# A change to a kernel

A Trainium2 kernel in Tile. Each change is traced through the code before it is run; then its result is given, and at the end why.

## The inputs

From the reference program:

~~~python
D_MODEL = 1024
BATCH = 1
SEQ = 256
DEPTH = 1
HEAD_DIM = 64
N_HEADS_A = 8
DILATED_PATTERNS = ((128, 1), (512, 4), (2048, 16))
N_HEADS_B = 4
DIFF_V_DIM = 2 * HEAD_DIM
WIDTH_A = N_HEADS_A * HEAD_DIM
WIDTH_B = N_HEADS_B * DIFF_V_DIM
N_ALIBI_HEADS = N_HEADS_A + N_HEADS_B
ALIBI_IDX_A = (0, 1, 3, 4, 6, 7, 9, 10)
ALIBI_IDX_B = (2, 5, 8, 11)
IN_SIZES = (WIDTH_A, WIDTH_A, WIDTH_A,
            N_HEADS_B * 2 * HEAD_DIM, N_HEADS_B * 2 * HEAD_DIM, WIDTH_B,
            D_MODEL, D_MODEL)
IN_TOTAL = sum(IN_SIZES)
Q_BLOCK = 128
MASK_VALUE = -1e30
N_EXPERTS = 32
TOP_K = 4
D_EXPERT = D_MODEL
SWIGLU_ALPHA = 1.702
SWIGLU_LIMIT = 7.0
MOE_BLOCK = 256
LN_EPS = 1e-5
SUBLN_EPS = 1e-5
DEEPNORM_ALPHA = (2.0 * DEPTH) ** 0.25
DEEPNORM_BETA = (8.0 * DEPTH) ** -0.25
kernel_name = "hybrid_dilated_diffattn_moe_encoder"
_drawn_inputs = setup_inputs
def setup_inputs(seed: int = 0) -> dict:
    key = jax.random.key(seed)
    ks = jax.random.split(key, 24)
    f32 = jnp.float32
    def nrm(k, shape, scale):
        return jax.random.normal(k, shape, f32) * scale
    col_scale = np.ones((IN_TOTAL,), np.float32)
    offs = np.concatenate([[0], np.cumsum(IN_SIZES)])
    col_scale[offs[2]:offs[3]] = DEEPNORM_BETA
    col_scale[offs[5]:offs[6]] = DEEPNORM_BETA
    return {
        "x": jax.random.normal(ks[0], (BATCH, SEQ, D_MODEL), f32),
        "w_in": nrm(ks[1], (DEPTH, D_MODEL, IN_TOTAL), D_MODEL ** -0.5) * jnp.asarray(col_scale),
        "b_in": nrm(ks[2], (DEPTH, IN_TOTAL), 0.01),
        "lambda_q1": nrm(ks[3], (DEPTH, HEAD_DIM), 0.1),
        "lambda_k1": nrm(ks[4], (DEPTH, HEAD_DIM), 0.1),
        "lambda_q2": nrm(ks[5], (DEPTH, HEAD_DIM), 0.1),
        "lambda_k2": nrm(ks[6], (DEPTH, HEAD_DIM), 0.1),
        "subln_g": 1.0 + nrm(ks[7], (DEPTH, DIFF_V_DIM), 0.02),
        "w_proj_a": nrm(ks[8], (DEPTH, WIDTH_A, D_MODEL), WIDTH_A ** -0.5),
        "w_proj_b": nrm(ks[9], (DEPTH, WIDTH_B, D_MODEL), WIDTH_B ** -0.5),
        "w_out": nrm(ks[10], (DEPTH, D_MODEL, D_MODEL), D_MODEL ** -0.5 * DEEPNORM_BETA),
        "b_out": nrm(ks[11], (DEPTH, D_MODEL), 0.01),
        "ln1_g": 1.0 + nrm(ks[12], (DEPTH, D_MODEL), 0.02),
        "ln1_b": nrm(ks[13], (DEPTH, D_MODEL), 0.02),
        "w_router": nrm(ks[14], (DEPTH, D_MODEL, N_EXPERTS), D_MODEL ** -0.5),
        "b_router": nrm(ks[15], (DEPTH, N_EXPERTS), 0.01),
        "w_up": nrm(ks[16], (DEPTH, N_EXPERTS, D_MODEL, 2 * D_EXPERT), D_MODEL ** -0.5),
        "b_up": nrm(ks[17], (DEPTH, N_EXPERTS, 2 * D_EXPERT), 0.01),
        "w_down": nrm(ks[18], (DEPTH, N_EXPERTS, D_EXPERT, D_MODEL), D_EXPERT ** -0.5 * DEEPNORM_BETA),
        "b_down": nrm(ks[19], (DEPTH, N_EXPERTS, D_MODEL), 0.01),
        "ln2_g": 1.0 + nrm(ks[20], (DEPTH, D_MODEL), 0.02),
        "ln2_b": nrm(ks[21], (DEPTH, D_MODEL), 0.02),
    }
def setup_inputs(seed=0):
    import zlib
    import numpy as np
    out = dict(_drawn_inputs(seed))
    spreads = {}
    factors = {'lambda_q1': 4.454,
     'lambda_k1': 3.542,
     'lambda_q2': 41.794,
     'subln_g': 6.367,
     'b_out': 4.079,
     'b_router': 4.124,
     'b_up': 8.0,
     'b_down': 8.0,
     'ln2_g': 8.695,
     'ln2_b': 8.113}
    for name, (base, spread) in spreads.items():
        noise = np.random.default_rng([zlib.crc32(name.encode()), seed]).standard_normal(out[name].shape)
        drawn = base * np.exp(spread * noise) if base else spread * noise
        out[name] = __import__('jax').numpy.asarray(drawn.astype(out[name].dtype))
    for name, factor in factors.items():
        out[name] = (out[name] * factor).astype(out[name].dtype)
    return out
~~~

## The kernel

This version passes the check below. Parts that the changes do not touch are left out, as marked.

~~~python
import math
from contextlib import ExitStack
import numpy as np
import concourse.bass as bass
import concourse.tile as tile
from concourse import mybir
from concourse._compat import with_exitstack
F32 = mybir.dt.float32
F32R = mybir.dt.float32r
BF16 = mybir.dt.bfloat16
I32 = mybir.dt.int32
AF = mybir.ActivationFunctionType
ALU = mybir.AluOpType
PSUM = bass.MemoryType.PSUM
DRAM = bass.MemoryType.DRAM
P = 128
D = 1024
T = 256
NT = T // P
KD = D // P
NE = 32
TOPK = 4
CAP = 64
HD = 64
FE = 1024
ALPHA = 2.0 ** 0.25
LAM0 = 0.8 - 0.6 * math.exp(0.0)
EPS = 1e-5
LIMIT = 7.0
SWA = 1.702
BIG = 3.0e38
SLOPES = (2.0 ** (-8.0 * np.arange(1, 13) / 12.0)).astype(np.float32)
IDX_A = (0, 1, 3, 4, 6, 7, 9, 10)
IDX_B = (2, 5, 8, 11)
C_ID, C_TRI, C_IO, C_DIST, C_NLC = 0, 128, 256, 384, 896
C_SEL = 1408
C_ALL = 1440
def constants():
    c = np.zeros((P, C_ALL), np.float32)
    p = np.arange(P)
    c[:, C_ID:C_ID + P] = np.eye(P)
    c[:, C_TRI:C_TRI + P] = (p[:, None] < p[None, :])
    c[:, C_IO:C_IO + P] = (p % CAP + 1)[None, :]
    c[:, C_SEL:] = (p[:, None] % NE == np.arange(NE)[None, :])
    t = np.arange(T)
    d = np.abs(t[:, None] - t[None, :])
    n = (d <= 64).astype(int) + (d % 4 == 0) + (d % 16 == 0)
    nlc = np.where(n > 0, -np.log(np.maximum(n, 1)), 1e30)
    for tt in range(NT):
        c[:, C_DIST + tt * T:C_DIST + (tt + 1) * T] = d[tt * P:(tt + 1) * P]
        c[:, C_NLC + tt * T:C_NLC + (tt + 1) * T] = nlc[tt * P:(tt + 1) * P]
    return c
def bcast(ap, n, inner):
    return bass.AP(tensor=ap.tensor, offset=ap.offset, ap=[[0, n], [1, inner]])
@with_exitstack
def encoder(ctx, tc, x, xt, w_mix, b_in, lam, b_out, ln1b, cols, b_r, w_ex, b_up, b_dn,
            cst, out):
    nc = tc.nc
    V, S, G, PE = nc.vector, nc.scalar, nc.gpsimd, nc.tensor
    big = ctx.enter_context(tc.tile_pool(name="big", bufs=1))
    const = ctx.enter_context(tc.tile_pool(name="const", bufs=1))
    small = ctx.enter_context(tc.tile_pool(name="small", bufs=2))
    moe = ctx.enter_context(tc.tile_pool(name="moe", bufs=1))
    SLOTS = ("a0", "qa", "qb", "tab", "v", "pt", "p", "gbc", "oa", "ob", "ga", "bup", "gb", "s0", "s1", "s2", "w0", "w1",
             "x0", "x1")
    def slot(n, dt=F32):
        return big.tile([P, 2048], dt, name=f"r_{n}", tag=f"r_{n}")
    def part(t, lo, n, a):
        return t[:, lo:lo + n].rearrange("p (a b) -> p a b", a=a)
    ident = const.tile([P, P], F32, name="ident")
    io1 = const.tile([P, P], F32, name="io1")
    ones = const.tile([P, P], F32, name="ones")
    V.memset(ones, 1.0)
    epsc = const.tile([P, 1], F32, name="epsc")
    V.memset(epsc, EPS)
    sel = const.tile([3 * NE, NE], BF16, name="sel")
    bupp = const.tile([3 * NE, 2 * FE], BF16, name="bupp")
    x1 = const.tile([P, NT, D], F32, name="x1")
    posm = const.tile([P, NT, NE], F32, name="posm")
    gat = const.tile([P, NT, NE], F32, name="gat")
    gatT = const.tile([NE + 1, NT, P], F32, name="gatT")
    cnti = const.tile([P, NE + 1], I32, name="cnti")
    here = {}
    stream = [("g", 0), ("u", 0)]
    for e in range(NE):
        stream += [(("g", e + 1), ("d", e), ("u", e + 1)), (("d", e),)][e == NE - 1]
    stream = [(b, e, m) for b, e in stream for m in range(4)]
    def load():
        n = len(here)
        b, e, m = stream[n]
        r = slot(SLOTS[n % len(SLOTS)])
        here[b, e, m] = part(r, 0, 2048, 2)
        c = 1024 if n == len(stream) - 1 else 2048
        for i in range(0, 2048, c):
            nc.sync.dma_start(r[:, i:i + c], w_ex[e, 4 * "gud".index(b) + m, :, i:i + c])
    def weights(b, e):
        while (b, e, 3) not in here:
            load()
        return lambda k: here[b, e, k // 2][:, k % 2]
    with ExitStack() as c1:
        c1.enter_context(tc.manual_schedule())
        psm = c1.enter_context(tc.tile_pool(name="psm", bufs=4, space=PSUM))
        pss = c1.enter_context(tc.tile_pool(name="pss", bufs=1, space=PSUM))
        pst = c1.enter_context(tc.tile_pool(name="pst", bufs=2, space=PSUM))
        xraw = x1.rearrange("p a (c t) -> p (a c) t", t=T)
        xtv = xt.rearrange("(k p) t -> p k t", p=P)
        sl = [slot(n) for n in ("s0", "s1", "s2")]
        slabs = {}
        def load_slab(n, c=2048):
            slabs[n] = sl[n % 3]
            for i in range(0, 2048, c):
                nc.sync.dma_start(slabs[n][:, i:i + c], w_mix[n, :, i:i + c])
# ... lines 113 to 117 left out
        bcol = const.tile([P, 73], F32, name="bcol")
        S.dma_start(bcol, cols[:, 0:73])
        load_slab(1)
        v = part(slot("v"), 0, 2048, NT)
        tb = slot("tab")
        dist, nlc, vbc = (part(tb, a, b, NT) for a, b in ((0, 512), (512, 512), (1024, 1024)))
        nc.sync.dma_start(vbc[:, 0], bcast(b_in[1024:1536], P, 512))
        load_slab(2)
        xs2 = [part(slot(n, F32R), 0, 2048, 4) for n in ("x0", "x1")]
        xhl = [xs2[k // 4][:, k % 4] for k in range(KD)]
        nbq = const.tile([P, 41], F32, name="nbq")
        V.tensor_scalar(nbq, bcol[:, :41], -0.125, None, op0=ALU.mult)
        g08 = const.tile([P, 1], F32, name="g08")
        V.tensor_scalar(g08, bcol[:, 40:41], 1.0 - LAM0, None, op0=ALU.mult)
        ws = [slot("w0", F32R), slot("w1", F32R)]
        pieces_in = {}
        def split(n):
# ... lines 135 to 148 left out
        def at(n, f, *a):
            hooks.setdefault(n, []).append((f, a))
        def next_piece(n):
            for f, a in hooks.pop(n - 1, ()):
                f(*a)
            if n + 3 < 28 * 4:
                split(n + 3)
            return pieces_in.pop(n)
# ... lines 157 to 169 left out
        def products_t(os, n, data, ks, last):
            for i, k in enumerate(ks):
                w = next_piece(n + i)
                for tt in range(NT):
                    h, l = data(k, tt)
                    PE.matmul(os[tt], h, w[:, :512], start=k == 0, stop=False)
                    PE.matmul(os[tt], h, w[:, 512:], start=False, stop=False)
                    PE.matmul(os[tt], l, w[:, :512], start=False, stop=k == last)
        def products_q(o, w, i, tt):
            for a in range(2):
                k = 2 * i + a
                (h, l), wh, wl = merged(k, tt), w[:, a * 256:(a + 1) * 256], w[:, 512 + a * 256:512 + (a + 1) * 256]
                PE.matmul(o, h, wh, start=k == 0, stop=False)
                PE.matmul(o, h, wl, start=False, stop=False)
                PE.matmul(o, l, wh, start=False, stop=k == KD - 1)
        def banks():
            return [psm.tile([P, 512], F32, name="pt", tag="mm") for _ in range(2)]
        qk = [part(slot(n), 0, 2048, 8) for n in ("qa", "qb")]
        gates = [part(slot(n), 0, 2048, NT) for n in ("ga", "gb")]
        gbc = slot("gbc")
        def x_of(k, tt):
            return xhl[k][:, tt * P:(tt + 1) * P], xhl[k][:, T + tt * P:T + (tt + 1) * P]
        def unit(n):
            b, c, u = n // 6, n // 2 % 3, n % 2
            pt = banks()
            if n >= 12 or c == 0:
                products_t(pt, 4 * n, x_of, range(KD), KD - 1)
            else:
                products_f(pt, 4 * n)
            for i in range(2):
                if n >= 12:
                    f = (n - 12) * 256
                    g = gates[f // 1024][:, i, f % 1024:f % 1024 + 512]
                    V.tensor_add(g, pt[i], gbc[:, f:f + 512])
                    if n >= 16:
                        S.activation(g, g, AF.Sigmoid)
                elif c == 0:
                    V.tensor_add(v[:, i, b * 512:b * 512 + 512], pt[i], vbc[:, b])
                else:
                    f = 12 * b + 4 * (c - 1) + 2 * u + i
                    o = qk[b][:, 4 * (c - 1) + 2 * u + i]
                    S.activation(o, pt[i][:, :T], AF.Identity, bias=(bcol if c == 2 else nbq)[:, f:f + 1], scale=1.0)
                    V.tensor_add(o, pt[i][:, T:], o)
        rp, rt = slot("p"), slot("pt")
        ps_ = [part(rp, i * 512, 512, NT) for i in range(4)]
        pTs = [part(rt, i * 512, 512, NT) for i in range(2)]
        tabs_ = [part(rt, 1024 + i * 512, 512, NT) for i in range(2)]
        count = {}
        def turn(name, ts):
            count[name] = count.get(name, -1) + 1
            return ts[count[name] % len(ts)]
        oT = [part(slot(n, F32R), 0, 2048, 8) for n in ("oa", "ob")]
        ob = moe.tile([P, 4, T], F32, name="ob", tag="y")
        def table(head, masked):
            t = turn("tab", tabs_)
            if masked:
                S.activation(t, dist, AF.Copy, scale=float(SLOPES[head]))
                G.tensor_add(t, t, nlc)
            else:
                S.activation(t, dist, AF.Copy, scale=float(SLOPES[head]))
            return t
        def softmaxes(b, c, tabs):
            sc = pss.tile([P, 2, NT, T], F32, name="sc")
# ... lines 233 to 236 left out
            nm = small.tile([P, 4], F32, name="nm")
            z = small.tile([P, 4], F32, name="z")
            ps = []
            for j in range(2):
                p = turn("p", ps_)
                for tt in range(NT):
                    i = 2 * j + tt
                    s = moe.tile([P, T], F32, name="s", tag=("gc", "sg", "at", "y2")[i])
# ... lines 245 to 248 left out
            rz = small.tile([P, 4], F32, name="rz")
            V.reciprocal(rz, z)
            held[b, c] = ps, rz
        held = {}
        def transposed(p, e):
            tp = pst.tile([P, NT, T], F32, name="pt", tag="tp")
            for st in range(NT):
                for tt in range(NT):
                    PE.transpose(tp[:, st, tt * P:(tt + 1) * P], p[:, tt, st * P:(st + 1) * P], ident)
            t = turn("pT", pTs)
            (S.copy if e is S else V.tensor_copy)(t, tp)
            return t
        def scaled_a(hp):
            ps, rz = held[0, hp]
            for j in range(2):
                V.tensor_scalar(ps[j][:, 0], ps[j][:, 0], rz[:, 2 * j:2 * j + 1], None, op0=ALU.mult)
                S.activation(ps[j][:, 1], ps[j][:, 1], AF.Copy, scale=rz[:, 2 * j + 1:2 * j + 2])
        def turned_a(hp):
            held[0, hp] = [transposed(p, e) for p, e in zip(held[0, hp][0], (S, V))]
        def values_a(hp):
            pts = held.pop((0, hp))
            pv = psm.tile([P, 512], F32, name="pv", tag="mm")[:, :T]
            for st in range(NT):
                for j in range(2):
                    c = (2 * hp + j) * HD
                    PE.matmul(pv[j * HD:(j + 1) * HD], v[:, st, c:c + HD], pts[j][:, st], start=st == 0,
                              stop=st == NT - 1)
            S.copy(oT[0][:, hp], pv)
            V.tensor_sub(oT[0][:, 4 + hp], pv, oT[0][:, hp].bitcast(F32))
        def scaled_b(h):
            (p1, p2), rz = held[1, h]
            nl2 = small.tile([P, 2], F32, name="nl2")
            V.tensor_scalar(nl2, rz[:, 2:4], nlam, None, op0=ALU.mult)
            for tt in range(NT):
                S.activation(p2[:, tt], p2[:, tt], AF.Copy, scale=nl2[:, tt:tt + 1])
                V.scalar_tensor_tensor(p1[:, tt], p1[:, tt], rz[:, tt:tt + 1], p2[:, tt], op0=ALU.mult, op1=ALU.add)
        def turned_b(h):
            held[1, h] = transposed(held[1, h][0][0], S)
        def values_b(h):
            dT = held.pop((1, h))
            pv = psm.tile([P, 512], F32, name="pv", tag="mm")[:, :T]
            c = 512 + h * P
            for st in range(NT):
                PE.matmul(pv, v[:, st, c:c + P], dT[:, st], start=st == 0, stop=st == NT - 1)
            S.copy(ob[:, h], pv)
        def squares_b():
            sq = part(rp, 0, 1024, 4)
            ms = pst.tile([P, 512], F32, name="pt", tag="tp")
            for h in range(4):
                S.activation(sq[:, h], ob[:, h], AF.Square)
                for tt in range(NT):
                    i = 2 * h + tt
                    PE.matmul(ms[:, i:i + 1], sq[:, h, tt * P:(tt + 1) * P], ones[:, 0:1], start=True, stop=True)
            S.activation(rq, ms[:, 0:8], AF.Sqrt, bias=epsc, scale=1.0 / P)
            V.reciprocal(rq, rq)
        def subln_b():
            rb = pss.tile([P, 8, P], F32, name="sc")
            for i in range(8):
                PE.matmul(rb[:, i], rq[:, i:i + 1].to_broadcast([P, P]), ident, start=True, stop=True)
            for h in range(4):
                V.scalar_tensor_tensor(ob[:, h], ob[:, h], g08, rb[:, 2 * h:2 * h + 2].rearrange("p a b -> p (a b)"),
                                       op0=ALU.mult, op1=ALU.mult)
            S.copy(oT[1][:, 0:4], ob)
            V.tensor_sub(oT[1][:, 4:8], ob, oT[1][:, 0:4].bitcast(F32))
        rq = small.tile([P, 8], F32, name="rq")
        lamt = moe.tile([P, 4, HD], F32, name="lamt", tag="oh", bufs=2)
        wr = moe.tile([P, KD, NE], F32, name="wr", tag="ot", bufs=2)
        trif = moe.tile([P, P], F32, name="trif", tag="ot", bufs=2)
        brr = small.tile([1, NE], F32, name="brr")
        def small_loads():
            nc.sync.dma_start(tb[:, 0:1024], cst[:, C_DIST:C_DIST + 1024])
            nc.sync.dma_start(ident, cst[:, C_ID:C_ID + P])
            nc.sync.dma_start(vbc[:, 1], bcast(b_in[2560:3072], P, 512))
            nc.sync.dma_start(lamt.rearrange("p a b -> p (a b)"), bcast(lam, P, 4 * HD))
        def more_loads():
            nc.sync.dma_start(wr.rearrange("p a b -> p (a b)"), cols[:, 73:73 + KD * NE])
            nc.sync.dma_start(brr, b_r[None, :])
            nc.sync.dma_start(trif, cst[:, C_TRI:C_TRI + P])
            nc.sync.dma_start(io1, cst[:, C_IO:C_IO + P])
            nc.sync.dma_start(sums, cst[:, C_SEL:])
            nc.sync.dma_start(bo, bcast(b_out, P, D))
        def x_loads():
            for tt in range(NT):
                nc.sync.dma_start(xs[:, tt], x[tt * P:(tt + 1) * P])
            nc.sync.dma_start(gbc, bcast(b_in[3072:5120], P, 2048))
        def lambdas():
            lp = moe.tile([P, 2, HD], F32, name="lp", tag="og")
            V.tensor_mul(lp, lamt[:, 0:2], lamt[:, 2:4])
            ls = small.tile([P, 2], F32, name="ls")
            V.tensor_reduce(ls, lp, axis=mybir.AxisListType.X, op=ALU.add)
            le = small.tile([P, 2], F32, name="le")
            S.activation(le, ls, AF.Exp)
            V.tensor_sub(nlam, le[:, 1:2], le[:, 0:1])
            V.tensor_scalar(nlam, nlam, -LAM0, None, op0=ALU.add)
        bup = slot("bup")[:3 * NE]
        def bias_loads():
            for i in range(3):
                nc.sync.dma_start(bup[i * NE:(i + 1) * NE], b_up)
        def bias_part(m):
            c = slice(m * 256, (m + 1) * 256)
            if m < 3:
                q = slice(m * NE, (m + 1) * NE)
                G.tensor_copy(sel[q], ident[q, q])
            G.tensor_copy(bupp[:, c], bup[:, c])
            G.tensor_sub(bup[:, c], bup[:, c], bupp[:, c])
            for i in range(1, 3):
                q = slice(i * NE, (i + 1) * NE)
                G.tensor_copy(bupp[q, c], bup[q, c])
            q = slice(2 * NE, 3 * NE)
            G.tensor_sub(bup[q, c], bup[q, c], bupp[q, c])
            G.tensor_copy(bupp[q, c], bup[q, c])
        xs = x1
        bo = moe.tile([P, D], F32, name="bo", tag="xe0")
        def residual_in(tt):
            V.scalar_tensor_tensor(xs[:, tt], xs[:, tt], ALPHA, bo, op0=ALU.mult, op1=ALU.add)
        def gate_sigmoids():
            S.activation(gates[0], gates[0], AF.Sigmoid)
        wrg = const.tile([P, KD, NE], F32, name="wrg")
        sums = const.tile([P, NE], F32, name="sums")
        lgb = const.tile([1, NE], F32, name="lgb")
        csm = const.tile([P, NE], F32, name="csm")
        lgbb = const.tile([P, NE], F32, name="lgbb")
        ones16 = const.tile([P, P], BF16, name="ones16")
        tri16 = const.tile([P, P], BF16, name="tri16")
        def router_parts():
            G.tensor_copy(ones16, ones)
            G.tensor_copy(tri16, trif)
            V.tensor_mul(wrg, wr, bcol[:, 41:49, None].to_broadcast([P, KD, NE]))
            pl = pst.tile([P, 512], F32, name="pt", tag="tp")
            PE.matmul(pl[:, 128:384], ones, wrg.rearrange("p a b -> p (a b)"), start=True, stop=True)
            V.tensor_reduce(csm, pl[:, 128:384].rearrange("p (a b) -> p b a", a=KD), axis=mybir.AxisListType.X, op=ALU.add)
            V.tensor_scalar(csm, csm, -1.0 / D, None, op0=ALU.mult)
            V.tensor_add(wrg, wrg, csm[:, None].to_broadcast([P, KD, NE]))
            for k in range(KD):
                PE.matmul(pl[:1, :NE], bcol[:, 49 + k:50 + k], wr[:, k], start=k == 0, stop=k == KD - 1)
            V.tensor_add(lgb, pl[:1, :NE], brr)
            PE.matmul(pl[:, 64:64 + NE], ones[0:1], lgb, start=True, stop=True)
            V.tensor_copy(lgbb, pl[:, 64:64 + NE])
        nlam = const.tile([P, 1], F32, name="nlam")
        def x_parts(k):
            q, xr = slice(k % 4, k % 4 + 2), xraw[:, k:k + 2]
            S.copy(xs2[k // 4][:, q, :T], xr)
            V.tensor_sub(xs2[k // 4][:, q, T:], xr, xs2[k // 4][:, q, :T].bitcast(F32))
        dummy = small.tile([P, 1], F32, name="dummy")
        tables = {}
        def tables_a(hp):
            tables[0, hp] = [table(IDX_A[2 * hp + j], True) for j in range(2)]
        def table_b(h):
            tables[1, h] = [table(IDX_B[h], False)] * 2
        def scores(b, c):
            softmaxes(b, c, tables.pop((b, c)))
        x_parts(0)
        split(0)
        split(1)
        x_parts(2)
        split(2)
        at(0, x_parts, 4)
        at(1, x_parts, 6)
        at(1, small_loads)
        at(5, more_loads)
        at(9, load)
        at(13, x_loads)
        at(20, lambdas)
        for i in range(4):
            for n, f in ((17, tables_a), (21, lambda i: scores(0, i)), (24, scaled_a), (26, turned_a), (28, values_a)):
                at(n + 5 * i, f, i)
            for n, f in ((43, table_b), (45, lambda i: scores(1, i)), (48, scaled_b), (50, turned_b), (52, values_b)):
                at(n + 5 * i, f, i)
        at(39, load)
        at(34, bias_loads)
        for i in range(8):
            at(46 + 7 * i, bias_part, i)
        for n in (63, 64, 69, 70, 75, 82, 93, 95, 97, 99, 101):
            at(n, load)
        at(69, squares_b)
        at(71, subln_b)
# ... lines 425 to 428 left out
        for n in range(20):
            if n < 12 and n % 6 > 1 or n % 2 == 0:
                unit(n)
        mh, ml = (part(slot(n, F32R), 0, 2048, KD) for n in ("x0", "x1"))
        def merged(k, tt):
            return mh[:, k, tt * P:(tt + 1) * P], ml[:, k, tt * P:(tt + 1) * P]
        def merge(h, br):
            pt = banks()
            products_t(pt, 80 + 8 * h + 4 * br, lambda k, tt: (oT[br][:, k, tt * P:(tt + 1) * P],
                                                              oT[br][:, 4 + k, tt * P:(tt + 1) * P]), range(4), 3)
            for tt in range(NT):
                c = slice(h * 512, (h + 1) * 512)
                g = gates[br][:, tt, c]
                V.tensor_mul(g, pt[tt], g)
                if br:
                    V.tensor_add(g, g, gates[0][:, tt, c])
        def merged_turned(h, tts):
            for tt in tts:
                tp = pst.tile([P, 4, P], F32, name="pt", tag="tp")
                for k in range(4):
                    PE.transpose(tp[:, k], gates[1][:, tt, (4 * h + k) * P:(4 * h + k + 1) * P], ident)
                o = slice(4 * h, 4 * h + 4), slice(tt * P, (tt + 1) * P)
                S.copy(mh[:, o[0], o[1]], tp)
                V.tensor_sub(ml[:, o[0], o[1]], tp, mh[:, o[0], o[1]].bitcast(F32))
        at(81, lambda: S.activation(dummy, gates[1][:, 1, 1023:1024], AF.Sqrt))
        at(90, merged_turned, 0, (0, 1))
        at(97, merged_turned, 1, (0,))
        at(98, merged_turned, 1, (1,))
        for h in range(2):
            for br in range(2):
                merge(h, br)
        st = const.tile([P, NT, 4, 6], F32, name="st")
        lgq = pss.tile([P, NT, 512], F32, name="lgq", tag="sc")
        lgp = lgq[:, :, P:P + NE]
        lq = const.tile([P, NT, P], F32, name="lq")
        def turned_x(u, tt, xT):
            tp = pst.tile([P, 2, P], F32, name="pt", tag="tp")
            for j in range(2):
                PE.transpose(tp[:, j], xs[:, tt, (2 * u + j) * P:(2 * u + j + 1) * P], ident)
            S.copy(xT[:, tt], tp)
        def logits(u, tt, xT):
            for j in range(2):
                k = 2 * u + j
                g = slice(k % 4 * NE, (k % 4 + 1) * NE)
                if u < 3:
                    PE.matmul(lgq[g, tt, :P], wrg[:, k], xT[:, tt, j], start=k < 4, stop=k >= 2)
                else:
                    PE.matmul(lgp[:, tt], xT[:, tt, j], wrg[:, k], start=False, stop=j == 1)
        def summed(u, tt, py):
            xq = xs[:, tt, u * 256:(u + 1) * 256]
            V.tensor_add(xq, py[tt], xq)
            V.bn_stats(st[:, tt, u], xq)
        mv = small.tile([P, NT, 2], F32, name="mv")
        rs = small.tile([P, NT], F32, name="rs")
        ri = small.tile([P, NT], F32, name="ri")
        nmr = small.tile([P, NT], F32, name="nmr")
        lg = const.tile([P, NT, NE], F32, name="lg")
        top = const.tile([P, NT, 8], F32, name="top")
        nv1 = small.tile([P, NT], F32, name="nv1")
        rep = const.tile([P, NT, NE], F32, name="rep")
        ex = const.tile([P, NT, NE], F32, name="ex")
        s16 = const.tile([P, NT, NE], BF16, name="s16")
        zs = small.tile([P, NT], F32, name="zs")
        V.memset(top, BIG)
        def stats(tt):
            V.bn_aggr(mv[:, tt], st[:, tt].rearrange("p a b -> p (a b)"))
            S.activation(rs[:, tt:tt + 1], mv[:, tt, 1:2], AF.Sqrt, bias=epsc, scale=1.0)
            V.reciprocal(ri[:, tt:tt + 1], rs[:, tt:tt + 1])
        def normed(tt):
            t = slice(tt, tt + 1)
            V.scalar_tensor_tensor(nmr[:, t], mv[:, tt, 0:1], -1.0, ri[:, t], op0=ALU.mult, op1=ALU.mult)
            for q in range(2):
                c = slice(q * 512, (q + 1) * 512)
                S.activation(x1[:, tt, c], xs[:, tt, c], AF.Identity, bias=nmr[:, t], scale=ri[:, t])
        def largest(tt):
            V.scalar_tensor_tensor(lg[:, tt], lgp[:, tt], ri[:, tt:tt + 1], lgbb, op0=ALU.mult, op1=ALU.add)
            t8 = small.tile([P, 8], F32, name="t8")
            V.max(t8, lg[:, tt])
            V.tensor_copy(top[:, tt, :TOPK], t8[:, :TOPK])
            V.match_replace(rep[:, tt], top[:, tt], lg[:, tt], -BIG)
            V.tensor_scalar(s16[:, tt], rep[:, tt], -1e38, None, op0=ALU.is_lt)
        xTs = [moe.tile([P, NT, 2, P], F32, name="xT", tag=t) for t in ("gc", "sg", "at", "y2")]
        def both(f, u):
            for tt in range(NT):
                f(u, tt, xTs[u])
        def logit_sums():
            for tt in range(NT):
                PE.matmul(lgp[:, tt], lq[:, tt], sums, start=True, stop=False)
# ... lines 517 to 520 left out
        py = banks()
# ... lines 522 to 525 left out
        py = banks()
# ... lines 527 to 530 left out
        for tt in range(NT):
            summed(2, tt, [p[:, :256] for p in py])
        py = [p[:, :256] for p in banks()]
        pieces = [next_piece(108 + i) for i in range(4)]
        def quarter(tt, i):
            products_q(py[tt], pieces[i], i, tt)
# ... lines 537 to 541 left out
        for tt in range(NT):
# ... lines 543 to 561 left out
        rk = pst.tile([P, 512], F32, name="pt", tag="tp")
        for tt in range(NT):
# ... lines 564 to 571 left out
    def onehot(pos):
        oh = moe.tile([P, NT, 2, CAP], F32, name="oh", tag="oh", bufs=2)
        sh = [P, NT, 2, CAP]
        V.tensor_tensor(oh, io1[:, :].rearrange("p (a b) -> p a b", a=2)[:, None].to_broadcast(sh),
                        pos[:, :, :, None].to_broadcast(sh), op=ALU.is_equal)
        return oh
    def gather_half(ps, oh, xe, h, tag="m"):
        px = ps.tile([P, 4, P], F32, name="px", tag=tag)
        for k in range(4):
            for tt in range(NT):
                PE.matmul(px[:, k], x1[:, tt, (4 * h + k) * P:(4 * h + k + 1) * P],
                          oh[:, tt].rearrange("p a b -> p (a b)"), start=tt == 0, stop=tt == NT - 1)
        for k in range(4):
            f = 41 + 4 * h + k
            S.activation(xe[:, 4 * h + k], px[:, k], AF.Identity, bias=bcol[:, f + 8:f + 9], scale=bcol[:, f:f + 1])
    def gates_of(ps, oh, i, g):
        sh = [P, NT, 2, CAP]
        og = moe.tile([P, NT, 2, CAP], F32, name="og", tag="og")
        V.tensor_mul(og, oh[:, :, i:i + 1].to_broadcast(sh), g[:, :, None, None].to_broadcast(sh))
        po = ps.tile([P, NT, P], F32, name="po", tag="m")
        for tt in range(NT):
            PE.transpose(po[:, tt], og[:, tt].rearrange("p a b -> p (a b)"), ident)
        ot = moe.tile([P, NT, P], F32, name="ot", tag="ot", bufs=2)
        V.tensor_copy(ot, po)
        return ot
    def up(ps, tag, xe, i, w, bias, o, hooks=()):
        pu = ps.tile([P, 512], F32, name="p" + tag)
        hooks = dict(hooks)
        for h in range(2):
            bias(pu[h * CAP:(h + 1) * CAP], o + h * 512)
        for k in range(KD):
            for h in range(2):
                PE.matmul(pu[h * CAP:(h + 1) * CAP], xe[:, k, i * CAP:(i + 1) * CAP],
                          w(k)[:, h * 512:(h + 1) * 512], start=False, stop=k == KD - 1)
            if k in hooks:
                hooks[k]()
        return pu
    def gate(pg):
        gc = moe.tile([P, 512], F32, name="gc", tag="gc")
        V.tensor_scalar(gc, pg, LIMIT, None, op0=ALU.min)
        sg = moe.tile([P, 512], F32, name="sg", tag="sg")
        S.activation(sg, gc, AF.Sigmoid, scale=SWA)
        V.tensor_mul(sg, sg, gc)
        return sg
    def glu(pu, sg):
        uc = moe.tile([P, 512], F32, name="uc", tag="gc")
        V.tensor_scalar(uc, pu, LIMIT, -LIMIT, op0=ALU.min, op1=ALU.max)
        V.scalar_tensor_tensor(uc, uc, 1.0, sg, op0=ALU.add, op1=ALU.mult)
        return uc
    def turned(ps, a):
        pa = ps.tile([P, 4, P], F32, name="pa", tag="m")
        for j in range(4):
            PE.transpose(pa[:, j], a[:, j * P:(j + 1) * P], ident)
        at = moe.tile([P, 4, P], F32, name="at", tag="at")
        S.copy(at, pa)
        return at
    def down(ps, at, w):
        pd = ps.tile([P, 512], F32, name="pd")
        for k in range(KD):
            for dh in range(2):
                PE.matmul(pd[dh * CAP:(dh + 1) * CAP], at[:, k % 4, k // 4 * CAP:(k // 4 + 1) * CAP],
                          w(k)[:, dh * 512:(dh + 1) * 512], start=k == 0, stop=k == KD - 1)
        y = moe.tile([P, 512], F32, name="y2", tag="y2")
        S.copy(y, pd)
        return y
    def routed(o, tt, dh, ot, y, start, stop):
        q = slice(dh * CAP, (dh + 1) * CAP)
        PE.matmul(o, ot[q, tt], y[q], start=start, stop=stop)
    with ExitStack() as c2:
        acc_ps = c2.enter_context(tc.tile_pool(name="acc_ps", bufs=1, space=PSUM, reuse_waits="tile"))
        ps = c2.enter_context(tc.tile_pool(name="ps", bufs=1, space=PSUM, reuse_waits="tile"))
        acc = [[acc_ps.tile([P, 512], F32, name=f"acc{tt}{dh}") for dh in range(2)] for tt in range(NT)]
        ordered = ExitStack()
        ordered.enter_context(tc.manual_schedule())
        def softmax4():
            for tt in range(NT):
                S.activation(ex[:, tt], lg[:, tt], AF.Exp, bias=nv1[:, tt:tt + 1], scale=1.0)
            V.tensor_mul(ex, ex, s16)
            V.tensor_reduce(zs, ex, axis=mybir.AxisListType.X, op=ALU.add)
            S.activation(dummy, zs[:, 0:1], AF.Sigmoid)
            V.reciprocal(zs, zs)
            V.tensor_mul(gat, ex, zs[:, :, None].to_broadcast([P, NT, NE]))
        def counts():
            ct = ps.tile([P, NE], F32, name="ct", tag="m")
            for tt in range(NT):
                PE.matmul(ct, ones16, s16[:, tt], start=tt == 0, stop=tt == NT - 1)
            cnt = const.tile([P, NE + 1], F32, name="cnt")
            V.tensor_copy(cnt[:, :NE], ct)
            V.tensor_reduce(cnt[:, NE:], cnt[:, :NE], axis=mybir.AxisListType.X, op=ALU.max)
            V.tensor_copy(cnti, cnt)
        bdn = moe.tile([NE + 1, D], F32, name="bdn", tag="y")
        V.memset(gatT[NE:NE + 1], ALPHA)
        def down_biases():
            gt = ps.tile([P, T], F32, name="gt", tag="m")
            for tt in range(NT):
                PE.transpose(gt[:NE, tt * P:(tt + 1) * P], gat[:, tt], ident)
            V.tensor_copy(gatT[:NE], gt[:NE].rearrange("e (a b) -> e a b", a=NT))
            for tt in range(NT):
                for dh in range(2):
                    PE.matmul(acc[tt][dh], gatT[:, tt], bdn[:, dh * 512:(dh + 1) * 512], start=False, stop=False)
        def spread(c, m):
            pr = ps.tile([P, 512], F32, name="pr", tag="m")
            for k in range(4):
                PE.matmul(pr[:, k * P:(k + 1) * P], bcol[:, c + k:c + k + 1].to_broadcast([P, P]), m, start=True, stop=True)
            return pr
        def residual(dh):
            ai = moe.tile([P, P], F32, name="ai", tag="og")
            V.tensor_scalar(ai, ident, ALPHA, None, op0=ALU.mult)
            pr = spread(41 + 4 * dh, ai)
            xg = moe.tile([P, NT, 512], F32, name="xg", tag="y")
            for tt in range(NT):
                V.tensor_mul(xg[:, tt], x1[:, tt, dh * 512:(dh + 1) * 512], pr)
                PE.matmul(acc[tt][dh], ident, xg[:, tt], start=False, stop=False)
        def bias_of(e):
            def bias(o, c):
                PE.matmul(o, sel[:, e:e + 1].to_broadcast([3 * NE, CAP]), bupp[:, c:c + 512], start=True, stop=False)
            return bias
        xes, ohs, ots, ys, acts = {}, {}, {}, {}, {}
        def prepare(q):
            ohs[q] = onehot(posm[:, :, 2 * q:2 * q + 2])
            xes[q] = moe.tile([P, KD, P], F32, name="xe", tag=f"xe{q % 2}")
        def gate_of(e, hooks=()):
            acts[e] = gate(up(ps, "g", xes[e // 2], e % 2, weights("g", e), bias_of(e), 0, hooks))
        def up_of(e, hooks=()):
            acts[e] = glu(up(ps, "u", xes[e // 2], e % 2, weights("u", e), bias_of(e), FE, hooks), acts[e])
        def turn_of(e):
            acts[e] = turned(ps, acts[e])
        def down_of(e):
            ys[e] = down(ps, acts.pop(e), weights("d", e))
        def gates_for(e):
            ots[e] = gates_of(ps, ohs[e // 2], e % 2, gat[:, :, e])
        def combine(e):
            ot, y = ots.pop(e), ys.pop(e)
            for tt in range(NT):
                for dh in range(2):
                    routed(acc[tt][dh], tt, dh, ot, y, e == 0, e == NE - 1)
        prepare(0)
        for h in range(2):
            gather_half(ps, ohs[0], xes[0], h, ("m", "pd")[h])
        softmax4()
        S.dma_start(bdn[:NE], b_dn)
        S.dma_start(bdn[NE:], ln1b[None, :])
        gate_of(0, {3: counts})
        up_of(0, {3: lambda: gates_for(0)})
        for e in range(NE):
            n = e + 1
            nq = n // 2 + 1
            more = n % 2 and nq < NE // 2
            def first(n=n, nq=nq):
                prepare(nq)
                gather_half(ps, ohs[nq], xes[nq], 0)
            if n < NE:
                hooks = {5: lambda e=e: turn_of(e)}
                if more:
                    hooks[1] = first
                if n == NE - 1:
                    rows2, fo = part(slot(SLOTS[4]), 0, 2048, 2), part(slot(SLOTS[5]), 0, 2048, 2)
                    def rows(j, dh):
                        S.copy(rows2[:, j, dh * 512:(dh + 1) * 512], spread(57 + 8 * j + 4 * dh, ident))
                    for k, a in zip((1, 2, 3, 4), ((0, 0), (0, 1), (1, 0), (1, 1))):
                        hooks[k] = lambda a=a: rows(*a)
                gate_of(n, hooks)
            else:
                S.activation(dummy, ots[e][:, 0, 0:1], AF.Sqrt, bias=epsc, scale=0.0)
                turn_of(e)
            down_of(e)
            if n < NE:
                hooks = {2: lambda e=e: combine(e), 6: lambda n=n: gates_for(n)}
                if more:
                    hooks[4] = lambda nq=nq: gather_half(ps, ohs[nq], xes[nq], 1)
                up_of(n, hooks)
            if e == 15:
                down_biases()
            if e in (17, 19):
                residual((e - 17) // 2)
            if e == 3:
                most = nc.values_load(cnti[0:1, NE:NE + 1], min_val=0, max_val=T)
        combine(NE - 1)
        def final(h):
            ms = small.tile([P, NT, 2], F32, name="ms2")
            rr = small.tile([P, NT], F32, name="rr2")
            rs = small.tile([P, NT], F32, name="rs2")
            nm = small.tile([P, 1], F32, name="nm2")
            sts = [small.tile([P, 2, 6], F32, name=f"st2{tt}") for tt in range(NT)]
            def stats(tt, i):
                V.bn_stats(sts[tt][:, i], h[tt][i])
            def root(tt):
                V.bn_aggr(ms[:, tt], sts[tt].rearrange("p a b -> p (a b)"))
                S.activation(rr[:, tt:tt + 1], ms[:, tt, 1:2], AF.Sqrt, bias=epsc, scale=1.0)
            def block(tt, i):
                c = slice(i * 512, (i + 1) * 512)
                o, r = fo[:, tt, c], rs[:, tt:tt + 1]
                if (tt, i) == (0, 1):
                    S.activation(o, h[tt][i], AF.Identity, bias=nm, scale=r)
                    G.tensor_mul(o, o, rows2[:, 0, c])
                    G.tensor_add(o, o, rows2[:, 1, c])
                else:
                    V.scalar_tensor_tensor(o, h[tt][i], ms[:, tt, 0:1], rows2[:, 0, c], op0=ALU.subtract, op1=ALU.mult)
                    V.scalar_tensor_tensor(o, o, r, rows2[:, 1, c], op0=ALU.mult, op1=ALU.add)
                ((S if (tt, i) == (0, 1) else nc.sync)).dma_start(out[tt * P:(tt + 1) * P, c], o)
            stats(0, 0)
# ... lines 773 to 780 left out
            for b in ((0, 0), (1, 0), (1, 1), (0, 1)):
                block(*b)
        final(acc)
        ordered.close()
        with tc.If(most > CAP), ExitStack() as c3:
            dr = c3.enter_context(tc.tile_pool(name="dr", bufs=1, space=DRAM))
            hs = part(slot(SLOTS[0]), 0, 2048, NT)
            for tt in range(NT):
                for i in range(2):
                    V.tensor_copy(hs[:, tt, i * 512:(i + 1) * 512], acc[tt][i])
            pg = part(slot(SLOTS[1]), 0, 2 * NE * NT, NE)
            for tt in range(NT):
                V.tensor_copy(pg[:, :, tt], posm[:, tt])
                V.tensor_copy(pg[:, :, NT + tt], gat[:, tt])
            pgd = dr.tile([P, NE, 2 * NT], F32, name="pgd")
            nc.sync.dma_start(pgd, pg)
            with tc.For_i(0, NE, 1) as e:
                n = nc.values_load(cnti[0:1, bass.ds(e, 1)], min_val=0, max_val=T)
                with tc.If(n > CAP):
                    ws = {}
                    names = iter(SLOTS[2:4] + SLOTS[6:])
                    for m in range(12):
                        r = slot(next(names))
                        ws["gud"[m // 4], m % 4] = part(r, 0, 2048, 2)
                        nc.sync.dma_start(r, w_ex[bass.ds(e, 1), m].rearrange("a p n -> p (a n)"))
                    r2 = slot(next(names))
                    rc = slot(next(names))
                    bt = r2[0:1]
                    nc.sync.dma_start(bt, b_up[bass.ds(e, 1)])
                    pc = rc[:, 0:2 * NT]
                    nc.sync.dma_start(pc, pgd[:, bass.ds(e, 1)].rearrange("p a c -> p (a c)"))
                    def bias(o, c):
                        PE.matmul(o, ones[0:1, :CAP], bt[:, c:c + 512], start=True, stop=False)
                    for m, b0 in enumerate((CAP, 3 * CAP)):
                        with tc.If(n > b0):
                            pos = small.tile([P, NT, 2], F32, name="pos")
                            for i in range(2):
                                V.tensor_scalar(pos[:, :, i], pc[:, :NT], float(-b0 - i * CAP), None, op0=ALU.add)
                            oh = onehot(pos)
                            xe = moe.tile([P, KD, P], F32, name="xe", tag="xe0")
                            for h in range(2):
                                gather_half(ps, oh, xe, h)
                            for i in range(2):
                                w = lambda b: lambda k: ws[b, k // 2][:, k % 2]
                                ot = gates_of(ps, oh, i, pc[:, NT:])
                                sg = gate(up(ps, "g", xe, i, w("g"), bias, 0))
                                a = glu(up(ps, "u", xe, i, w("u"), bias, FE), sg)
                                y = down(ps, turned(ps, a), w("d"))
                                for tt in range(NT):
                                    for dh in range(2):
                                        pc2 = ps.tile([P, 512], F32, name="pc2", tag="m")
                                        routed(pc2, tt, dh, ot, y, True, True)
                                        hv = hs[:, tt, dh * 512:(dh + 1) * 512]
                                        V.tensor_add(hv, hv, pc2)
            final([[hs[:, tt, i * 512:(i + 1) * 512] for i in range(2)] for tt in range(NT)])
_INS = ["x", "xt", "w_mix", "b_in", "lam", "b_out", "ln1_b", "cols",
        "b_router", "w_ex", "b_up", "b_down", "cst"]
def kernel(**inputs):
    import concourse.bacc as bacc
    from concourse.bass_utils import run_bass_kernel_spmd
    a = {k: np.asarray(v)[0] for k, v in inputs.items()}
    a["xt"] = np.ascontiguousarray(a["x"].T)
    a["lam"] = np.concatenate([a["lambda_q1"], a["lambda_q2"], a["lambda_k1"], a["lambda_k2"]])
    rows = np.concatenate([a[k] for k in ("b_in", "subln_g", "ln1_g", "ln1_b", "ln2_g", "ln2_b")]).reshape(-1, P)
    wr = a["w_router"].reshape(KD, P, NE).transpose(1, 0, 2).reshape(P, KD * NE)
    a["cols"] = np.concatenate([rows.T, wr], axis=1)
    a["cst"] = constants()
    def tiles(w, r0, rows, columns):
        w = w[r0:r0 + rows * P].reshape(rows, P, -1, columns).transpose(2, 1, 0, 3)
        return w.reshape(-1, P, 2048)
    def wide(w):
        h = [tiles(w, r, 4, 512) for r in range(0, len(w), 512)]
        return np.stack(h, axis=1).reshape(-1, P, 2048)
    wi = a["w_in"]
    a["w_mix"] = np.concatenate(
        [wide(wi[:, 1024:1536]), tiles(wi[:, :1024], 0, KD, 256), wide(wi[:, 2560:3072]), tiles(wi[:, 1536:2560], 0, KD, 256)]
        + [wide(wi[:, 3072:])]
        + [wide(a[w][:, h * 512:(h + 1) * 512]) for h in range(2) for w in ("w_proj_a", "w_proj_b")]
        + [wide(a["w_out"][:, :512]), tiles(a["w_out"][:, 512:], 0, KD, 256)])
    up = a["w_up"].reshape(NE, 4, 2, P, 2, FE).transpose(0, 4, 1, 3, 2, 5).reshape(NE, 8, P, 2048)
    dn = a["w_down"].reshape(NE, 4, 2, P, D).transpose(0, 1, 3, 2, 4).reshape(NE, 4, P, 2048)
    a["w_ex"] = np.concatenate([up, dn], axis=1)
    nc = bacc.Bacc("TRN2", target_bir_lowering=False, num_devices=1)
    arrays, args = {}, []
    for name in _INS:
        v = np.ascontiguousarray(a[name])
        arrays["in_" + name] = v
        args.append(nc.dram_tensor("in_" + name, v.shape, mybir.dt.from_np(v.dtype), kind="ExternalInput").ap())
    o = nc.dram_tensor("out_0", (T, D), F32, kind="ExternalOutput").ap()
    with tile.TileContext(nc) as tc:
        encoder(tc, *args, o)
    r = run_bass_kernel_spmd(nc, [arrays], core_ids=[0])
    return r.results[0]["out_0"].reshape(1, T, D)
~~~

## The check

Each version is built for the chip and then run in the instruction-level simulator with its race detector on. The run must end, and the outputs must be finite and agree with the reference within bounds. A version can fail by a data race, a semaphore race, a deadlock, NaN or inf, wrong values, a read of memory that it has not written, or a refusal by the build. The simulator fills memory that was never written with NaN and refuses most reads of bytes that still belong to an earlier tile. Tile gives a tile its slot at its first write; tiles of one tag take their slots in the order in which the code first writes them, while other ready work may be reordered; a deadlock over slots is found when the kernel is built.

## Change 1, to the kernel above

~~~diff
--- before.py
+++ after.py
@@ -61,7 +61,7 @@
     const = ctx.enter_context(tc.tile_pool(name="const", bufs=1))
     small = ctx.enter_context(tc.tile_pool(name="small", bufs=2))
     moe = ctx.enter_context(tc.tile_pool(name="moe", bufs=1))
-    SLOTS = ("a0", "qa", "qb", "tab", "v", "pt", "p", "gbc", "oa", "ob", "ga", "bup", "gb", "s0", "s1", "s2", "w0", "w1",
+    SLOTS = ("a0", "a1", "a2", "qa", "qb", "tab", "v", "pt", "p", "gbc", "oa", "ob", "ga", "bup", "gb", "s0", "s1", "s2", "w0", "w1",
              "x0", "x1")
     def slot(n, dt=F32):
         return big.tile([P, 2048], dt, name=f"r_{n}", tag=f"r_{n}")
@@ -219,7 +219,7 @@
             count[name] = count.get(name, -1) + 1
             return ts[count[name] % len(ts)]
         oT = [part(slot(n, F32R), 0, 2048, 8) for n in ("oa", "ob")]
-        ob = moe.tile([P, 4, T], F32, name="ob", tag="y")
+        ob = moe.tile([P, 4, T], F32, name="ob", tag="xe1")
         def table(head, masked):
             t = turn("tab", tabs_)
             if masked:
@@ -363,7 +363,7 @@
             V.scalar_tensor_tensor(xs[:, tt], xs[:, tt], ALPHA, bo, op0=ALU.mult, op1=ALU.add)
         def gate_sigmoids():
             S.activation(gates[0], gates[0], AF.Sigmoid)
-        wrg = const.tile([P, KD, NE], F32, name="wrg")
+        wrg = moe.tile([P, KD, NE], F32, name="wrg", tag="oh", bufs=2)
         sums = const.tile([P, NE], F32, name="sums")
         lgb = const.tile([1, NE], F32, name="lgb")
         csm = const.tile([P, NE], F32, name="csm")
@@ -406,7 +406,8 @@
         at(1, x_parts, 6)
         at(1, small_loads)
         at(5, more_loads)
-        at(9, load)
+        for n in (9, 10, 12):
+            at(n, load)
         at(13, x_loads)
         at(20, lambdas)
         for i in range(4):
@@ -460,7 +461,7 @@
         st = const.tile([P, NT, 4, 6], F32, name="st")
         lgq = pss.tile([P, NT, 512], F32, name="lgq", tag="sc")
         lgp = lgq[:, :, P:P + NE]
-        lq = const.tile([P, NT, P], F32, name="lq")
+        lq = moe.tile([P, NT, P], F32, name="lq", tag="og")
         def turned_x(u, tt, xT):
             tp = pst.tile([P, 2, P], F32, name="pt", tag="tp")
             for j in range(2):
@@ -659,16 +660,20 @@
             V.tensor_copy(cnt[:, :NE], ct)
             V.tensor_reduce(cnt[:, NE:], cnt[:, :NE], axis=mybir.AxisListType.X, op=ALU.max)
             V.tensor_copy(cnti, cnt)
-        bdn = moe.tile([NE + 1, D], F32, name="bdn", tag="y")
         V.memset(gatT[NE:NE + 1], ALPHA)
-        def down_biases():
+        def bias_rows(dh):
+            bdn = moe.tile([NE + 1, 512], F32, name="bdn", tag="y")
+            S.dma_start(bdn[:NE], b_dn[:, dh * 512:(dh + 1) * 512])
+            S.dma_start(bdn[NE:], ln1b[None, dh * 512:(dh + 1) * 512])
+            return bdn
+        def turned_gates():
             gt = ps.tile([P, T], F32, name="gt", tag="m")
             for tt in range(NT):
                 PE.transpose(gt[:NE, tt * P:(tt + 1) * P], gat[:, tt], ident)
             V.tensor_copy(gatT[:NE], gt[:NE].rearrange("e (a b) -> e a b", a=NT))
-            for tt in range(NT):
-                for dh in range(2):
-                    PE.matmul(acc[tt][dh], gatT[:, tt], bdn[:, dh * 512:(dh + 1) * 512], start=False, stop=False)
+        def down_biases(dh, bdn):
+            for tt in range(NT):
+                PE.matmul(acc[tt][dh], gatT[:, tt], bdn, start=False, stop=False)
         def spread(c, m):
             pr = ps.tile([P, 512], F32, name="pr", tag="m")
             for k in range(4):
@@ -678,10 +683,10 @@
             ai = moe.tile([P, P], F32, name="ai", tag="og")
             V.tensor_scalar(ai, ident, ALPHA, None, op0=ALU.mult)
             pr = spread(41 + 4 * dh, ai)
-            xg = moe.tile([P, NT, 512], F32, name="xg", tag="y")
-            for tt in range(NT):
-                V.tensor_mul(xg[:, tt], x1[:, tt, dh * 512:(dh + 1) * 512], pr)
-                PE.matmul(acc[tt][dh], ident, xg[:, tt], start=False, stop=False)
+            for tt in range(NT):
+                xg = moe.tile([P, 512], F32, name="xg", tag="y")
+                V.tensor_mul(xg, x1[:, tt, dh * 512:(dh + 1) * 512], pr)
+                PE.matmul(acc[tt][dh], ident, xg, start=False, stop=False)
         def bias_of(e):
             def bias(o, c):
                 PE.matmul(o, sel[:, e:e + 1].to_broadcast([3 * NE, CAP]), bupp[:, c:c + 512], start=True, stop=False)
@@ -709,8 +714,6 @@
         for h in range(2):
             gather_half(ps, ohs[0], xes[0], h, ("m", "pd")[h])
         softmax4()
-        S.dma_start(bdn[:NE], b_dn)
-        S.dma_start(bdn[NE:], ln1b[None, :])
         gate_of(0, {3: counts})
         up_of(0, {3: lambda: gates_for(0)})
         for e in range(NE):
@@ -740,8 +743,12 @@
                 if more:
                     hooks[4] = lambda nq=nq: gather_half(ps, ohs[nq], xes[nq], 1)
                 up_of(n, hooks)
-            if e == 15:
-                down_biases()
+            if e in (9, 11):
+                bdn = bias_rows((e - 9) // 2)
+            if e == 9:
+                turned_gates()
+            if e in (10, 12):
+                down_biases((e - 10) // 2, bdn)
             if e in (17, 19):
                 residual((e - 17) // 2)
             if e == 3:
@@ -860,7 +867,7 @@
     up = a["w_up"].reshape(NE, 4, 2, P, 2, FE).transpose(0, 4, 1, 3, 2, 5).reshape(NE, 8, P, 2048)
     dn = a["w_down"].reshape(NE, 4, 2, P, D).transpose(0, 1, 3, 2, 4).reshape(NE, 4, P, 2048)
     a["w_ex"] = np.concatenate([up, dn], axis=1)
-    nc = bacc.Bacc("TRN2", target_bir_lowering=False, num_devices=1)
+    nc = bacc.Bacc("TRN2", target_bir_lowering=False, num_devices=1, dynamic_dma_scratch_size=4096)
     arrays, args = {}, []
     for name in _INS:
         v = np.ascontiguousarray(a[name])
~~~

### Trace

1. The diff, in order.
   - `SLOTS` gains "a1" and "a2" after "a0": 22 names, two new 8 KiB tags in `big`.
   - `ob` moves from moe tag "y" to "xe1".
   - `wrg` moves from `const` to moe tag "oh" (bufs=2).
   - `at(9, load)` becomes loads at hooks 9, 10 and 12.
   - `lq` moves from `const` to moe tag "og".
   - `bdn` becomes [33, 512] per half in tag "y", loaded by `bias_rows`; `turned_gates` and `down_biases(dh, bdn)` replace the single function.
   - `xg` becomes one [P, 512] tile per `tt`, tag "y".
   - The two early `S.dma_start(bdn...)` lines go.
   - The loop calls move from e == 15 to e in 9..12.
   - `dynamic_dma_scratch_size=4096` is passed to Bacc.

2. Space. Added: 2 × 2048 × 4 = 16384 bytes per partition. Freed: tag "y" falls from 4096 to 2048 (`bdn` and `xg` are now 512 floats), 2048. `wrg` leaves `const`, 8 × 32 × 4 = 1024, and fits the 1024-byte "oh" slots (`lamt` is 4 × 64 × 4). `lq` leaves, 2 × 128 × 4 = 1024, equal to `og`. `ob` is 4 × 256 × 4 = 4096, equal to `xe`. The Trainium skill's SBUF page gives a 16 KiB descriptor scratch, for the software-generated queue; 4096 frees 12288. 2048 + 1024 + 1024 + 12288 = 16384, so the net growth is 0 bytes. Every printed DMA is issued by `nc.sync` or `S`, so the scratch is not used by a printed line.

3. `ob` in "xe1". Written by `values_b` and `subln_b`, last read in `subln_b` (hook 71). The next "xe1" tile is `xes[1]`, first written in hook 1 of `gate_of(1)`, far later. The order is ob, xe[1], xe[3]; nothing needs `ob` after `oT[1]` is made. That closes on the copies into `oT[1]`.

4. `wrg` in "oh". Order of first writes: `lamt` (hook 1), `wrg` (`router_parts`, whose hook is in left-out lines), then `oh` of `prepare(0)` and `prepare(1)`. `prepare(0)` takes `lamt`'s slot, free after `lambdas`; `prepare(1)` takes `wrg`'s, whose last printed readers are `logits` in the first phase. No reader of `wrg` follows the second phase's start.

5. `lq` in "og". `lp` dies in `lambdas`; `lq` is read by `logit_sums`; the next "og" tile is `og` in `gates_for(0)`, hook 3 of `up_of(0)`. The writers of `lq` are in left-out lines. The printed order holds no conflict.

6. `bdn` halves. e=9: `bias_rows(0)` takes "y", then `turned_gates` fills `gatT[:NE]`; row 32 was memset to ALPHA. e=10: two matmuls of [33,128] against [33,512] into `acc[tt][0]`. e=11: the new `bdn` waits for those matmuls, which precede it and do not depend on a later ACT instruction. e=12: half 1. Could the accumulation start be lost? `combine(0)`, with `start=True`, runs in `up_of(1)` during e=0; these use `start=False` later, and `combine(31)` stops. The sum is the same in another order. Nothing lost.

7. `xg`. At e=17, tile 0 is written by V and read by PE; tile 1's write waits for that matmul and then feeds the next. `pr` stays in its "m" bank until both multiplies have read it. V waits on PE for an earlier matmul only, so no cycle arises here.

8. Slot cycle, early loads. `load` uses `SLOTS[n % len(SLOTS)]`. Pieces 0, 1, 2 go to a0, a1, a2 at hooks 9, 10, 12; no other tile uses a1 or a2 by then. Hook 39 takes n=3 to "qa", the name the second load took before; later hooks shift equally, so each load meets the same first-phase slab as before.

9. Slot cycle, end. The stream has 2 × 4 + 31 × 12 + 4 = 384 pieces. Groups of four: g0, u0, then g(e+1), d(e), u(e+1) from group 2 + 3e. For e=30: g31 is 368–371, d30 is 372–375, u31 is 376–379, and d31 is 380–383. With 20 slots, 384 mod 20 = 4: pieces 380–383 filled slots 0–3, and slots 4 and 5 last held 364 and 365 (u30). With 22 slots, 22 × 17 = 374: piece 378 goes to slot 4 and 379 to slot 5. Slot 4 is now "qb", slot 5 "tab".

10. Question: who else uses slots 4 and 5? `rows2, fo = part(slot(SLOTS[4]), ...), part(slot(SLOTS[5]), ...)`, still by index, made when n == 31. `rows2` is first written by `S.copy(rows2[:, j, ...], spread(...))` in hooks 1–4 of `gate_of(31)`. By then `weights("g", 31)` has emitted pieces up to 371, so the previous "qb" tile is piece 356 (g30, m=0), already consumed. `rows2` takes "qb".

11. Could piece 378 have been emitted before that write? Loads outside `weights` are first-phase hooks only; `weights` stops at the piece asked for, so once the stream catches up nothing runs ahead. `weights("u", 31)` is called in `up_of(31)`, after `gate_of(31)` and `down_of(30)`. So the order of first writes in tag "r_qb", with bufs=1, is 356, `rows2`, 378.

12. When is `rows2` released? Its readers are in `final`: the two `V.scalar_tensor_tensor` lines of `block`, with `rows2[:, 0, c]` and `rows2[:, 1, c]`, and the G lines, with `h = acc`; the overflow branch calls `final` again. These come after `combine(NE - 1)`, which needs `ys[31]`, which needs `acts[31]` from `up_of(31)`. That `up` reads `here["u", 31, 2]`, piece 378.

13. The cycle: the DMA of 378 waits for the release of `rows2`; the release waits for `final`; `final` waits for `combine(31)`; that waits for `up_of(31)`'s matmuls at k=4 and 5, which wait for 378. No printed line breaks it. `fo` is harmless: its first write is in `final`, after 379 has been consumed.

14. Overflow branch: `SLOTS[2:4] + SLOTS[6:]` gives 18 names for 14 tiles, and still skips indices 4 and 5. Enough.

15. Weighing: space, moved tiles and split biases close. The one fault is the index-based `SLOTS[4]` after the ring length changed, certain on every schedule and met over slots at build time, before any value exists. The forecast is a deadlock.

Verdict before the run: it deadlocks (chance of passing: 4 in 100).

### Result

The version deadlocked.

~~~text
DeadlockException: Deadlock detected!
Tile r_qb_5827 (needed by I-5828, InstDMACopy from kernel.py::95) is waiting for a slot of tag 'r_qb' (without tag= or offset=, a tile's tag is its name) of pool 'big' (bufs=1); all of that tag's slots are held by r_qb_5731.
If the tiles on a line above must be live at the same time, raise bufs= for their tag or give some of them another tag.
  line 877, in kernel: with tile.TileContext(nc) as tc:
~~~

## Trying a fix

Steps 9 to 13 found it: the waiting `r_qb_5827`, filled by DMA `I-5828`, is piece 378, and the holder `r_qb_5731` is `rows2`. A repair must put `rows2` and `fo` where no piece follows, indices 10 and 11, and make the overflow branch skip those.

~~~diff
--- before.py
+++ after.py
@@ -729,5 +729,5 @@
                     hooks[1] = first
                 if n == NE - 1:
-                    rows2, fo = part(slot(SLOTS[4]), 0, 2048, 2), part(slot(SLOTS[5]), 0, 2048, 2)
+                    rows2, fo = part(slot(SLOTS[10]), 0, 2048, 2), part(slot(SLOTS[11]), 0, 2048, 2)
                     def rows(j, dh):
                         S.copy(rows2[:, j, dh * 512:(dh + 1) * 512], spread(57 + 8 * j + 4 * dh, ident))
@@ -806,5 +806,5 @@
                 with tc.If(n > CAP):
                     ws = {}
-                    names = iter(SLOTS[2:4] + SLOTS[6:])
+                    names = iter(SLOTS[2:10] + SLOTS[12:])
                     for m in range(12):
                         r = slot(next(names))
~~~

384 mod 22 is 10, so slots 10 and 11 last hold pieces 362 and 363, both of d29 and consumed before `gate_of(31)`; no piece follows `rows2` or `fo`. The branch keeps 18 names for 14 tiles and adds no bytes. The remaining risk is a conflict of the moved `wrg`, `lq` or `ob` with a left-out line. A pass is likely. Chance of passing: 88 in 100.

The patched version passed the check.

The run confirms that moving `rows2` and `fo` with the overflow list clears the deadlock; the list was not tested alone, and the patched version was not run on a chip. The patch cures the fault for the check and gives up no part of the change. "A repair must put `rows2` and `fo`" overstates: `fo` could stay (step 13), and indices 12 and 13 also serve, the list skipping them.

## Why change 1 failed

With 20 names, slot 4's next piece after 364 would have been 384, past the stream's end at 383; that protected `slot(SLOTS[4])` in the passing kernel.

The deciding rule is that a tag's only slot stays held until its tile's last readers finish, so a piece those readers depend on may not wait for it. The rule comes from the message and the language, the ring arithmetic from the code.

On a chip. The build stops while the instructions are being ordered, so no program exists and nothing reaches a chip.

The trace in hindsight. The forecast was right. Steps 9 to 13 decided it, and they hold.

Step 11's claim that only first-phase hooks load outside `weights` rests partly on left-out lines, and steps 4 and 5 name left-out hooks and writers.

The patched version keeps the moved `ob`, `wrg`, `lq`, the split `bdn` and `xg`, and the 4096-byte scratch. So the tiles of step 2 fit, though its exact sum is not shown, and the closings of steps 3 to 7 are borne out by that run in the simulator. Whether the overflow branch ran is not shown.

To carry over. When the length of a slot ring changes, recompute every tile that is taken from it by a fixed index: check with the new modulus that the tile's last readers do not depend on a later streamed piece that takes that slot. A later piece that those readers do not need may wait for the slot, as long as nothing those readers need is ordered behind it or behind the work that uses it.
